# A change to a kernel

A Trainium2 kernel in Tile. Each change is traced through the code before it is run; then its result is given, and at the end why.

## The inputs

From the reference program:

~~~python
D_MODEL = 1024
BATCH = 1
SEQ = 1024
DEPTH = 1
D_CONV = D_MODEL
CONV_A_WIDTH = 3
GDN_HEADS = D_MODEL // 128
HEAD_K = 128
HEAD_V = 128
KEY_DIM = GDN_HEADS * HEAD_K
VAL_DIM = GDN_HEADS * HEAD_V
CONV_QKV_WIDTH = 5
N_DIR = 2
CHUNK = 64
NORM_EPS = 1e-6
L2_EPS = 1e-6
SPLITS = (D_CONV, D_CONV, D_CONV, D_CONV,
          KEY_DIM, KEY_DIM, VAL_DIM, VAL_DIM,
          N_DIR * GDN_HEADS, N_DIR * GDN_HEADS,
          D_MODEL, D_MODEL)
N_IN = sum(SPLITS)
kernel_name = "hybrid_conv_gdn_bidir_adaln"
_drawn_inputs = setup_inputs
def setup_inputs(seed: int = 0) -> dict:
    key = jax.random.key(seed)
    ks = jax.random.split(key, 16)
    f32 = jnp.float32
    x = jax.random.normal(ks[0], (BATCH, SEQ, D_MODEL), f32)
    c = jax.random.normal(ks[1], (BATCH, D_MODEL), f32)
    w_ada = jax.random.normal(ks[2], (DEPTH, D_MODEL, 3 * D_MODEL), f32) * D_MODEL ** -0.5
    b_ada = jax.random.normal(ks[3], (DEPTH, 3 * D_MODEL), f32) * 0.02
    norm_w = 1.0 + 0.01 * jax.random.normal(ks[4], (DEPTH, D_MODEL), f32)
    w_in = jax.random.normal(ks[5], (DEPTH, D_MODEL, N_IN), f32) * D_MODEL ** -0.5
    conv_a_w = jax.random.normal(ks[6], (DEPTH, CONV_A_WIDTH, D_CONV), f32) * CONV_A_WIDTH ** -0.5
    conv_qkv_w = jax.random.normal(ks[7], (DEPTH, CONV_QKV_WIDTH, 2 * KEY_DIM + VAL_DIM), f32) * CONV_QKV_WIDTH ** -0.5
    a_log = jnp.log(jax.random.uniform(ks[8], (DEPTH, N_DIR, GDN_HEADS), f32, 1.0, 16.0))
    dt = jnp.exp(jax.random.uniform(ks[9], (DEPTH, N_DIR, GDN_HEADS), f32,
                                    float(np.log(1e-3)), float(np.log(1e-1))))
    dt_bias = dt + jnp.log(-jnp.expm1(-dt))
    gdn_norm_w = 1.0 + 0.01 * jax.random.normal(ks[10], (DEPTH, HEAD_V), f32)
    w_pa = jax.random.normal(ks[11], (DEPTH, D_CONV, D_MODEL), f32) * D_CONV ** -0.5
    w_pb = jax.random.normal(ks[12], (DEPTH, VAL_DIM, D_MODEL), f32) * VAL_DIM ** -0.5
    w_o = jax.random.normal(ks[13], (DEPTH, D_MODEL, D_MODEL), f32) * D_MODEL ** -0.5
    final_norm_w = 1.0 + 0.01 * jax.random.normal(ks[14], (D_MODEL,), f32)
    return {"x": x, "c": c, "w_ada": w_ada, "b_ada": b_ada, "norm_w": norm_w, "w_in": w_in,
            "conv_a_w": conv_a_w, "conv_qkv_w": conv_qkv_w, "a_log": a_log, "dt_bias": dt_bias,
            "gdn_norm_w": gdn_norm_w, "w_pa": w_pa, "w_pb": w_pb, "w_o": w_o,
            "final_norm_w": final_norm_w}
def setup_inputs(seed=0):
    import zlib
    import numpy as np
    out = dict(_drawn_inputs(seed))
    spreads = {}
    factors = {'norm_w': 5.217, 'gdn_norm_w': 64.0, 'final_norm_w': 33.173, 'a_log': 8.0, 'dt_bias': 8.0}
    for name, (base, spread) in spreads.items():
        noise = np.random.default_rng([zlib.crc32(name.encode()), seed]).standard_normal(out[name].shape)
        drawn = base * np.exp(spread * noise) if base else spread * noise
        out[name] = __import__('jax').numpy.asarray(drawn.astype(out[name].dtype))
    for name, factor in factors.items():
        out[name] = (out[name] * factor).astype(out[name].dtype)
    return out
~~~

## The kernel

This version passes the check below. Parts that the changes do not touch are left out, as marked.

~~~python
from contextlib import ExitStack, contextmanager
import concourse.bass as bass
import concourse.tile as tile
from concourse import mybir
from concourse._compat import with_exitstack
from concourse.masks import make_identity
F32 = mybir.dt.float32
F32R = mybir.dt.float32r
AF = mybir.ActivationFunctionType
ALU = mybir.AluOpType
PSUM = bass.MemoryType.PSUM
DRAM = bass.MemoryType.DRAM
P = 128
T = 1024
KT = 8
H = 8
NC = 8
# ... lines 18 to 25 stand in the diff
XS = 'apvapvav'
EV = 'vvva'
# ... lines 28 to 33 stand in the diff
        self.key, self.ready, self.left, self.after = (prio, seq), 0.0, 0, []
class Slot:
    def __init__(self):
        self.read, self.write, self.fill = {}, {}, {}
        self.reads, self.writes, self.fills = [], [], []
class Scheduler:
    WINDOW = 3.413
    def __init__(self, pe):
        self.pe, self.t, self.prio, self.seq = pe, 0.0, 2, 0
        self.where, self.count, self.slots = {}, {}, {}
        self.free, self.queue, self.table, self.waiting = {}, {}, None, 0
        self.done, self.held, self.busy = set(), set(), {}
    @contextmanager
    def priority(self, n):
        before, self.prio = self.prio, n
# ... lines 49 to 52 left out
    def after(self, engine, *ends):
        return max((t + self.hop(e, engine) for d in ends for e, t in d.items()), default=0.0)
# ... lines 55 to 66 left out
        slot = self.where.get(name, name)
# ... lines 68 to 79 left out
        op.fill = fill
# ... lines 81 to 101 left out
        load = 1.28 if op.table and op.table != self.table else 0.0
        self.table = op.table or self.table
        op.issue()
        self.free[op.engine] = at + op.cost + load
# ... lines 106 to 162 left out
        elif what in ("matmul", "transpose"):
# ... lines 164 to 178 left out
    def run(self, streams):
        live = [[g, next(g)] for g in streams]
        while live or self.waiting:
# ... lines 182 to 185 left out
                    while s[1][0] in ("need", "tile", "free", "mark") and self.ready(*s[1]) is not None:
# ... lines 187 to 207 left out
            else:
                assert engine is not None, "streams wait for each other"
# ... lines 210 to 212 left out
class Engine:
    def __init__(self, sched, name, engine):
        self._sched, self._name, self._engine = sched, name, engine
# ... lines 216 to 225 left out
    def __getattr__(self, op):
        real = getattr(self._engine, op)
        def call(*args, **kw):
            aps = [x for x in args if isinstance(x, bass.AP)]
            outs = aps[:1] + [kw[k] for k in ("out", "accum_out") if k in kw]
            ins = aps[1:] + [v for k, v in kw.items() if k not in ("out", "accum_out") and isinstance(v, bass.AP)]
            outs = [o for o in outs if o is not None]
# ... lines 233 to 237 left out
def block(ctx: ExitStack, tc: tile.TileContext, x, cT, wada, wadag, badaT, nwT, win, wab, cva, cvq,
          alog, dtb, gnw, wpa, wpb, wo, fnw, out, dbg=None):
    nc = tc.nc
    sched = Scheduler(nc.tensor)
    V, S, G, Q = (Engine(sched, n, e) for n, e in (("dve", nc.vector), ("act", nc.scalar), ("pool", nc.gpsimd),
                                                   ("dma", nc.sync)))
# ... lines 244 to 250 stand in the diff
    pc = pool("pc", 2, space=PSUM)
    po = pool("po", 2, space=PSUM)
    ident = cp.tile([P, P], F32, name="ident")
    make_identity(nc, ident)
# ... lines 255 to 259 left out
    cva_t = cp.tile([P, 8, 3], F32, name="cva_t")
    gnw_t = cp.tile([P, 1], F32, name="gnw_t")
    sc_t = cp.tile([P, KT], F32, name="sc_t")
    badaT_t = cp.tile([P, 24], F32, name="badaT_t")
    gcol = cp.tile([P, KT], F32, name="gcol")
# ... lines 265 to 272 stand in the diff
    m_d = dr.tile([8, P, T], F32, name="m_d")
    def ch(c, w=P):
        return slice(w * c, w * c + w)
# ... lines 276 to 281 left out
    def free(ps):
        return "free", ps
    def tile_of(pl, shape, tag, name, bufs, dtype=F32):
        return "tile", pl, shape, tag, name, bufs, dtype
# ... lines 286 to 297 stand in the diff
            yield from kmul(ps, weights[name], k, half)
        return ps
    def load_weights(pl, src, name, tag="w", spare=None):
        hi = yield tile_of(pl, [P, KT * P], f"{tag}hi", f"wh_{name}", 2, F32R)
        lo = yield tile_of(pl, [P, KT * P], f"{tag}lo", f"wl_{name}", 2, F32R)
        for q in range(2):
            if spare is None:
                raw = yield tile_of(wp, [P, 512], "wraw", f"wr_{name}_{q}", 2)
            else:
                if q == 0:
                    whole = yield staged(spare, f"wr_{name}")
                raw = whole[:, ch(q, 512)]
# ... lines 310 to 313 left out
        weights[name] = hi, lo
        yield "mark", ("w", name)
    def loader(i=0, n=None):
        while n is None or i < n:
            yield "need", ("want", i)
            if wanted[i] is None:
                return
            yield from load_weights(wp, *wanted[i])
            i += 1
    def want(src, name):
# ... lines 324 to 338 stand in the diff
    G.memset(maskB, 0.0)
    G.affine_select(out=maskF, in_=maskF, pattern=[[1, P]], compare_op=ALU.is_ge, fill=NEG,
                    base=0, channel_multiplier=-1)
# ... lines 342 to 351 stand in the diff
    negeg = gc_.tile([P, 16, NC], F32, name="negeg")
    eg, esuf, gl = exps[:, 0], exps[:, 1], exps[:, 2]
    with tc.tile_pool(name="st", bufs=1) as st:
        cT_t = st.tile([P, KT], F32, name="cT_t")
# ... lines 356 to 365 left out
        G.affine_select(out=triF, in_=ones, pattern=[[1, P]], compare_op=ALU.is_ge, fill=0.0,
                        base=0, channel_multiplier=-1)
        G.affine_select(out=triB, in_=ones, pattern=[[-1, P]], compare_op=ALU.is_ge, fill=0.0,
                        base=0, channel_multiplier=1)
        lowh = st.tile([P, P], F32, name="lowh")
        G.affine_select(out=lowh, in_=ones, pattern=[[0, P]], compare_op=ALU.is_ge, fill=0.0,
                        base=63, channel_multiplier=-1)
# ... lines 373 to 378 left out
        V.tensor_tensor(sufB, ones, triB, ALU.subtract)
        V.tensor_tensor(triBc, lowh, sufB, ALU.subtract)
        selab = st.tile([64, 32], F32, name="selab")
        V.tensor_tensor(selab, ident[0:64, 0:32], ident[0:64, 32:64], ALU.add)
# ... lines 383 to 389 stand in the diff
        wab1 = st.tile([P, KT, P], F32R, name="wab1")
        wab2 = st.tile([P, KT, P], F32R, name="wab2")
        G.memset(wab1.bitcast(F32), 0.0)
        G.memset(wab2.bitcast(F32), 0.0)
# ... lines 394 to 397 left out
        def load_x(t):
            xt = yield tile_of(st, [P, T], "xt", f"xt{t}", 8)
# ... lines 400 to 419 left out
            acc = yield tile_of(st, [P, 2, 256], "acc", f"acc{k}", 3)
# ... lines 421 to 449 left out
                        tiles.append((yield tile_of(st, [P, T], "xt", f"wada{k}_{j}", 8)))
# ... lines 451 to 457 left out
        def norm_x():
            nb = 0
            for t in range(8):
                yield "need", ("xl", t)
                xt = xts[t]
                for q in range(2):
                    ps = yield get(pc, f"xtp{t}_{q}", xt)
                    for k in range(4):
                        yield tr(ps[:, ch(k)], xt[:, ch(4 * q + k)])
                    dst, srcp = xnT[:, 4 * q : 4 * q + 4, ch(t)], ps.rearrange("p (k t) -> p k t", k=4)
                    with urgent():
                        if EV[nb % len(EV)] == "a":
                            S.activation(dst, srcp, AF.Copy)
                        else:
                            V.tensor_copy(dst, srcp)
                    yield free(ps)
                    nb += 1
                yield "mark", ("x", t)
            yield "mark", "x"
        def modulate():
            psm = yield get(pg, "psm")
            for k in range(KT):
                yield "need", ("ada", k)
                for j in range(2):
                    for i in range(2):
                        yield mm(psm[:, 2 * k + j : 2 * k + j + 1], sums[k][:, i, ch(j)], ones[:, 0:1],
                                 start=i == 0, stop=i == 1)
                with urgent():
                    V.scalar_tensor_tensor(mod[:, 2 * k : 2 * k + 1], psm[:, 2 * k : 2 * k + 1], bp1[:, k : k + 1],
                                           nw_t[:, k : k + 1], ALU.add, ALU.mult)
                    V.tensor_tensor(mod[:, 2 * k + 1 : 2 * k + 2], psm[:, 2 * k + 1 : 2 * k + 2],
                                    badaT_t[:, k : k + 1], ALU.add)
                yield "mark", ("mod", k)
# ... lines 491 to 497 stand in the diff
                    hlo.append((yield staged(f"hlo{k}", f"hlo{k}", F32R)))
                n = 2 if k < SPLIT else 1
                for half in range(n):
                    for t in range(8 * half // n, 8 * (half + 1) // n):
                        yield "need", ("x", t)
# ... lines 503 to 509 stand in the diff
                                                                 hhi[k][:, sl].bitcast(F32), ALU.subtract)
                    for i in range(half, half + 3 - n):
                        yield "mark", ("h", k, i)
        abTs = []
        def first_weights():
            for n, name, spare in ((K0, "k0", "hlo5"), (Q0, "q0", "hhi4"), (V0, "v0", "hlo4")):
                yield "need", name
                yield from load_weights(wp if n == V0 else st, win[n], name, "w" if n == V0 else "f", spare)
            yield want(win[K0 + 1], "k1")
        def outer(names):
            banks = {}
            for k in range(KT):
                for half in range(2):
                    yield "need", ("h", k, half)
                    for pl, name in names:
                        if (name, half) not in banks:
                            yield "need", ("w", name)
# ... lines 527 to 538 stand in the diff
            for half in range(2):
                ab.append((yield get(pg, f"ab_{half}")))
                sl = ch(half, 512)
                for k in range(KT):
                    yield "need", ("h", k, half)
                    yield mm(ab[half], wab1[:, k, :], hhi[k][:, sl], start=k == 0, stop=False)
                    yield mm(ab[half], wab2[:, k, :], hlo[k][:, sl], start=False, stop=k == KT - 1)
            abT = yield tile_of(st, [P, T], "xt", "abT", 8)
            abTs.append(abT[0:64])
            with urgent():
                for half in range(2):
                    V.tensor_copy(abT[0:64, ch(half, 512)], ab[half][0:64, :])
                    yield free(ab[half])
            yield "mark", "ab"
# ... lines 553 to 564 stand in the diff
            V.tensor_scalar(ea, ea, -1.0, None, ALU.mult)
            abT = abTs[0]
            abp = yield get(pg, "abp", abT)
# ... lines 568 to 570 left out
            sp = (yield tile_of(st, [P, T], "xt", "sp", 8)).rearrange("p (i a c) -> p i a c", i=8, c=NC)
            xs, ax, e_, z_, z2, pl, g = (sp[:, i] for i in range(7))
# ... lines 573 to 591 left out
            gf, gb = (g[:, 8 * d : 8 * d + 8, :].rearrange("p a c -> p (a c)") for d in range(2))
# ... lines 593 to 599 left out
            ps = yield get(pg, "rows_ps", gcm, exps)
            rowsT = yield tile_of(st, [P, T], "xt", "rowsT", 8)
            for i, (src, dst) in enumerate(((gcm, gr_d), (eg, er_d))):
                yield tr(ps[:, ch(i)], src.rearrange("p a c -> p (a c)"))
# ... lines 604 to 610 stand in the diff
    et2 = gp.tile([P, 256], F32, name="et2")
    def big(tag, name, bufs=1):
        return tile_of(gp, [P, T], tag, name, bufs)
    def conv5(xp, ct, dst):
        V.tensor_scalar(dst, xp[:, 0:T], cvq_t[:, ct, 0:1], None, ALU.mult)
# ... lines 616 to 629 stand in the diff
        dst = yield big(tag, f"{name}T{h}", bufs)
# ... lines 631 to 637 stand in the diff
            ps = yield from product_of(f"{name}{j}", half)
# ... lines 639 to 654 stand in the diff
        if h >= 2:
            yield ("need", ("chain_e", h - 2))
        kT = tiles["k", h]
        ktok = yield big("ktok", f"ktok{h}", 2)
        kss = yield tile_of(gp, [P, 5, NC], "kss", f"kss{h}", 2)
        cols = yield tile_of(gp, [P, 3, 2, NC], "cols", f"cols{h}", 2)
        D = []
# ... lines 662 to 664 left out
        N = []
# ... lines 666 to 668 left out
        for half in range(2):
# ... lines 670 to 690 left out
        for half in range(2):
# ... lines 692 to 725 left out
        ghead[h] = dict(kT=kT, ktok=ktok, A=D, D=D, N=N, N3=N3, Vb=Vb, bk=bk, wk=wk, sk=kss[:, 3])
# ... lines 727 to 732 left out
        kT, D = gh["kT"], gh["D"]
        qT = tiles["q", h]
# ... lines 735 to 739 left out
        for half in range(2):
# ... lines 741 to 747 left out
        for half in range(2):
# ... lines 749 to 762 left out
        vp = gh["vp"] = yield big("vp", f"vp{h}", 2)
        vT, sk = tiles["v", h], gh["sk"]
        for half in range(2):
# ... lines 766 to 773 left out
    def chain(h):
# ... lines 775 to 778 left out
        kT, ktok, A, N, N3, Vb, bk, wk = (gh[n] for n in ("kT", "ktok", "A", "N", "N3", "Vb", "bk", "wk"))
# ... lines 780 to 793 left out
        pairs = ((0, 0, 1), (0, 2, 3), (1, 3, 2), (1, 1, 0))
# ... lines 795 to 846 left out
        qg, qss, vp = gh["qg"], gh["qss"], gh["vp"]
# ... lines 848 to 855 left out
        seen = [0] * NC
# ... lines 857 to 901 left out
        os_ = vp
        for half in range(2):
# ... lines 904 to 911 left out
        G.tensor_tensor(oss[:, 2], oss[:, 1], pos_half[:, 0:8], ALU.pow)
        for c in range(NC):
            V.tensor_scalar(os_[:, ch(c)], os_[:, ch(c)], oss[:, 2, c : c + 1], None, ALU.mult)
        yield ("mark", ("chain_e", h))
# ... lines 916 to 923 stand in the diff
                yield tr(ps[:, ch(cc)], os_[:, ch(4 * half + cc)])
            V.scalar_tensor_tensor(sz[:, ch(half, 512)], ps, gnw_t[:, 0:1], sz[:, ch(half, 512)], ALU.mult, ALU.mult)
            yield free(ps)
        Q.dma_start(yb_d[h], sz)
# ... lines 928 to 958 stand in the diff
            for n in job[3]:
                yield "need", n
            yield "need", ("w", job[1])
# ... lines 962 to 972 stand in the diff
            lo = wp.tile([P, KT * P], F32R, tag="wlo", name=f"wl_{name}")
            for q in range(2):
                raw = wp.tile([P, 512], F32, tag="wraw", name=f"wr_{name}_{q}")
                Q.dma_start(raw, src[:, ch(q, 512)])
                S.activation(hi[:, ch(q, 512)], raw, AF.Copy)
                G.tensor_tensor(lo[:, ch(q, 512)], raw, hi[:, ch(q, 512)].bitcast(F32), ALU.subtract)
        return hi, lo
    def product(w, mhi, mlo, half, name):
        ps = bank((pp, pg)[half], f"pp_{name}_{half}")
        for k in range(KT):
            wh, wl = (t[:, ch(k)] for t in w)
            sl = ch(half, 512)
            PE.matmul(ps, wh, mhi[k][:, sl], start=k == 0, stop=False)
            PE.matmul(ps, wh, mlo[k][:, sl], start=False, stop=False)
# ... lines 987 to 1064 stand in the diff
            raw = wp.tile([P, 512], F32, tag="wraw", name=f"wor{n}_{k}")
            Q.dma_start(raw, wo[:, k, ch(n, 512)])
        if n == 0:
            hi, lo = (fp.tile([P, 512], F32R, name=f"wo{p}{k}") for p in "hl")
        elif k < 4:
            if k % 2 == 0:
                pair[:] = [wp.tile([P, T], F32R, tag=f"w{p}", name=f"wo{p}{k}_1") for p in ("hi", "lo")]
            hi, lo = (t[:, ch(k % 2, 512)] for t in pair)
        else:
            hi, lo = (ep.tile([P, 512], F32R, name=f"wo{p}{k}_1") for p in "hl")
        S.activation(hi, raw, AF.Copy)
# ... lines 1076 to 1082 stand in the diff
            Q.dma_start(m, m_d[j])
            sg = ms.tile([P, T], F32, tag="sg", name=f"sgb{j}")
            Q.dma_start(sg, sgb_d[j])
            for half in range(2):
                ps = product(w, bhi, blo, half, f"pb{j}")
                sl = ch(half, 512)
                V.tensor_tensor(sg[:, sl], ps, sg[:, sl], ALU.mult)
                G.tensor_tensor(m[:, sl], m[:, sl], sg[:, sl], ALU.add)
                S.activation(mhi[j][:, sl], m[:, sl], AF.Copy)
# ... lines 1092 to 1098 stand in the diff
    for half in range(2):
        ps = bank((pc, po)[half], f"gbc{half}")
        for jj in range(4):
            j = 4 * half + jj
# ... lines 1103 to 1108 left out
    def out_product(n, t, lo, hi, pl):
        w = hi - lo
        ps = bank(pl, f"fo{n}_{t}_{lo}")[:, 0:w]
        for k in range(KT):
            wh, wl = (a[:, lo:hi] for a in wos[n][k])
# ... lines 1114 to 1116 left out
        sl = slice(512 * n + lo, 512 * n + hi)
# ... lines 1118 to 1150 left out
    V.tensor_scalar(yf[:, 0:512], yf[:, 0:512], ss[4], None, ALU.mult)
    for q, half in ((Q, 0), (nc.scalar, 1)):
        q.dma_start(out[0, ch(7), ch(half, 512)], yf[:, ch(half, 512)])
def layout(inputs):
# ... lines 1155 to 1163 stand in the diff
    ada = cols(f("w_ada")[0]).reshape(24, P, 8, P)
    return {
        "x": np.ascontiguousarray(f("x")),
        "cT": np.ascontiguousarray(f("c")[0].reshape(8, P).T),
        "wada": np.ascontiguousarray(np.concatenate([ada[8:16], ada[0:8]], axis=3)),
# ... lines 1169 to 1175 stand in the diff
        "alog": np.ascontiguousarray(f("a_log")[0].reshape(1, 16)),
        "dtb": np.ascontiguousarray(f("dt_bias")[0].reshape(1, 16)),
        "gnw": np.ascontiguousarray(f("gdn_norm_w")[0].reshape(P, 1)),
        "wpa": cols(f("w_pa")[0]),
# ... lines 1180 to 1183 left out
def build(nc, arrays, dbg=None, **kw):
    aps = {n: nc.dram_tensor(f"in_{n}", a.shape, mybir.dt.from_np(a.dtype), kind="ExternalInput").ap()
           for n, a in arrays.items()}
    out = nc.dram_tensor("out_0_dram", (1, 1024, 1024), F32, kind="ExternalOutput").ap()
    with tile.TileContext(nc, **kw) as tc:
        block(tc, *aps.values(), out, **({"dbg": dbg} if dbg else {}))
# ... lines 1190 to 1196 stand in the diff
    return r.results[0]["out_0_dram"]
~~~

## The check

Each version is built for the chip and then run in the instruction-level simulator with its race detector on. The run must end, and the outputs must be finite and agree with the reference within bounds. A version can fail by a data race, a semaphore race, a deadlock, NaN or inf, wrong values, a read of memory that it has not written, or a refusal by the build. The simulator fills memory that was never written with NaN and refuses most reads of bytes that still belong to an earlier tile. Tile gives a tile its slot at its first write; tiles of one tag take their slots in the order in which the code first writes them, while other ready work may be reordered; a deadlock over slots is found when the kernel is built.

## Change 1, to the kernel above

~~~diff
--- before.py
+++ after.py
@@ -18,8 +18,9 @@
 EPS = 1e-6
 NEG = -1.0e4
 A_BG, A_CG, A_X, A_Z, Q0, K0, V0, Z0, G_A, G_B = (8 * i for i in range(10))
-START = 6
 RESERVE = 4
+TAIL = 2
+AHEAD = 5
 HOPS = {'same': 0.15, 'other': 0.2, 'from pe': 0.4, 'to pe': 0.35}
 ORDER = "x0 b x1 x2 x3 k0 a0 x4 x5 x6 x7 q0 a1 v0 a2 a3 a4 a5 a6 a7".split()
 SPLIT = 2
@@ -28,6 +29,7 @@
 LW = "gg"
 ADA = (0, 1)
 LO_POOL = (2, 5)
+KORDER = (0, 2, 4, 6, 1, 3, 5, 7)
 class Op:
     def __init__(self, engine, issue, cost, extra, table, prio, seq):
         self.engine, self.issue, self.cost, self.extra, self.table = engine, issue, cost, extra, table
@@ -244,7 +246,6 @@
     def pool(name, bufs, **kw):
         return ctx.enter_context(tc.tile_pool(name=name, bufs=bufs, **kw))
     cp = pool("cp", 1)
-    wp = pool("wp", 2)
     dr = pool("dr", 1, space=DRAM)
     pp = pool("pp", 2, space=PSUM)
     pg = pool("pg", 2, space=PSUM)
@@ -265,8 +266,10 @@
     one = cp.tile([P, 1], F32, name="one")
     G.memset(one, 1.0)
     sga_d = dr.tile([8, P, T], F32, name="sga_d")
-    sza_d = dr.tile([8, P, T], F32, name="sza_d")
     sgb_d = dr.tile([8, P, T], F32, name="sgb_d")
+    sz_d = dr.tile([8, P, T], F32, name="sz_d")
+    y_d = dr.tile([8, P, T], F32, name="y_d")
+    raw_d = dr.tile([4, P, T], F32, name="raw_d")
     yb_d = dr.tile([8, P, T], F32, name="yb_d")
     gr_d = dr.tile([16, T], F32, name="gr_d")
     er_d = dr.tile([16, T], F32, name="er_d")
@@ -286,12 +289,12 @@
     def urgent():
         return sched.priority(0)
     def kmul(ps, w, k, half):
-        wh, wl = (t[:, ch(k)] for t in w)
+        wh, wl = (t[:, ch(KORDER.index(k))] for t in w)
         sl = ch(half, 512)
         yield mm(ps, wh, hhi[k][:, sl], start=k == 0, stop=False)
         yield mm(ps, wh, hlo[k][:, sl], start=False, stop=False)
         yield mm(ps, wl, hhi[k][:, sl], start=False, stop=k == KT - 1)
-    weights, wanted, early = {}, [], {}
+    weights, wanted = {}, []
     def product_of(name, half, pl=pp):
         ps = yield get(pl, f"pp_{name}_{half}", weights[name][0])
         for k in range(KT):
@@ -324,15 +327,19 @@
         wanted.append(None if src is None else (src, name))
         return "mark", ("want", len(wanted) - 1)
     ctx.enter_context(tc.manual_schedule(engines={nc.tensor.engine}))
+    gc_ = ctx.enter_context(tc.tile_pool(name="gc", bufs=1))
     hctx = ctx.enter_context(ExitStack())
     hp = hctx.enter_context(tc.tile_pool(name="hp", bufs=1))
     hhi = [hp.tile([P, T], F32R, name=f"hhi{k}") for k in range(4)]
     hlo = [hp.tile([P, T], F32R, name=f"hlo{k}") for k in range(4)]
     def staged(tag, name, dtype=F32):
         return tile_of(hp, [P, T], tag, name, 1, dtype)
-    gctx = ctx.enter_context(ExitStack())
-    gctx.enter_context(tc.manual_schedule(engines={e.engine for e in (nc.vector, nc.scalar, nc.gpsimd, nc.sync)}))
-    gc_ = gctx.enter_context(tc.tile_pool(name="gc", bufs=1))
+    others = {e.engine for e in (nc.vector, nc.scalar, nc.gpsimd, nc.sync)}
+    xr = tc.tile_pool(name="xr", bufs=1, side="right")
+    xnT = xr.__enter__().tile([P, KT, T], F32, name="xnT")
+    sctx = ExitStack()
+    wp = sctx.enter_context(tc.tile_pool(name="wp", bufs=2))
+    sctx.enter_context(tc.manual_schedule(engines=others))
     maskF = gc_.tile([P, P], F32, name="maskF")
     maskB = gc_.tile([P, P], F32, name="maskB")
     G.memset(maskF, 0.0)
@@ -342,10 +349,6 @@
     G.affine_select(out=maskB, in_=maskB, pattern=[[-1, P]], compare_op=ALU.is_ge, fill=NEG,
                     base=0, channel_multiplier=1)
     masks = (maskF, maskB)
-    xpads = [gc_.tile([P, T + 4], F32, name=f"xpad{i}") for i in range(2)]
-    for xp in xpads:
-        G.memset(xp[:, 0:2], 0.0)
-        G.memset(xp[:, T + 2 : T + 4], 0.0)
     gcm = gc_.tile([P, 16, NC], F32, name="gcm")
     beta = gc_.tile([P, 16, NC], F32, name="beta")
     exps = gc_.tile([P, 3, 16, NC], F32, name="exps")
@@ -383,7 +386,6 @@
         ea = st.tile([P, 16], F32, name="ea")
         bp1 = st.tile([P, KT], F32, name="bp1")
         ones_c = ones[:, 0:1]
-        xnT = st.tile([P, KT, T], F32, name="xnT")
         mod = st.tile([P, 16], F32, name="mod")
         wabr = st.tile([P, KT, 32], F32, name="wabr")
         Q.dma_start(wabr, wab)
@@ -491,7 +493,7 @@
             yield free(psm)
         def hidden():
             for k in range(KT):
-                hx = yield tile_of(st, [P, T], "hx", f"hx{k}", 2)
+                hx = xnT[:, k]
                 if k > 3:
                     yield "need", ("w", "v0")
                     hhi.append((yield staged(f"hhi{k}", f"hhi{k}", F32R)))
@@ -503,7 +505,7 @@
                     yield "need", ("mod", k)
                     sl = ch(half, T // n)
                     with urgent():
-                        V.tensor_scalar(hx[:, sl], xnT[:, k, sl], mod[:, 2 * k : 2 * k + 1], mod[:, 2 * k + 1 : 2 * k + 2],
+                        V.tensor_scalar(hx[:, sl], hx[:, sl], mod[:, 2 * k : 2 * k + 1], mod[:, 2 * k + 1 : 2 * k + 2],
                                         ALU.mult, ALU.add)
                         S.activation(hhi[k][:, sl], hx[:, sl], AF.Copy)
                         (G if k in LO_POOL else V).tensor_tensor(hlo[k][:, sl], hx[:, sl],
@@ -527,12 +529,16 @@
                             banks[name, half] = yield get(pl, f"{name}_{half}")
                         yield from kmul(banks[name, half], weights[name], k, half)
             return banks
+        def spill(i, banks, name):
+            t = yield tile_of(st, [P, T], "xt", f"raw{i}", 8)
+            for half in range(2):
+                S.activation(t[:, ch(half, 512)], banks[name, half], AF.Copy)
+                yield free(banks[name, half])
+            Q.dma_start(raw_d[i], t)
         def first_products():
             banks = yield from outer(((po, "k0"), (pp, "q0")))
             for i, name in enumerate(("k0", "q0")):
-                for half in range(2):
-                    S.activation(xpads[i][:, 2 + 512 * half : 514 + 512 * half], banks[name, half], AF.Copy)
-                    yield free(banks[name, half])
+                yield from spill(i, banks, name)
         def decay_product():
             yield "need", "x"
             ab = []
@@ -553,12 +559,11 @@
         def next_products():
             yield "need", "x"
             banks = yield from outer(((pc, "v0"),))
-            early["v0"] = [banks["v0", half] for half in range(2)]
-            yield want(win[Q0 + 1], "q1")
+            yield from spill(2, banks, "v0")
             yield "need", ("w", "k1")
-            early["k1"] = []
             for half in range(2):
-                early["k1"].append((yield from product_of("k1", half, po)))
+                banks["k1", half] = yield from product_of("k1", half, po)
+            yield from spill(3, banks, "k1")
         def decays():
             yield "need", "ab"
             S.activation(ea, alog_t, AF.Exp)
@@ -604,7 +609,170 @@
                 S.activation(rowsT[:, ch(i)], ps[:, ch(i)], AF.Copy)
                 Q.dma_start(dst.rearrange("a (c p) -> (a c) p", c=NC), rowsT[:, ch(i)])
             yield free(ps)
-        sched.run([loads(), modulate(), hidden(), norm_x(), first_products(), decay_product(), decays(), next_products(), first_weights(), loader(0, 2)])
+        sched.run([loads(), modulate(), hidden(), norm_x(), first_products(), decay_product(), decays(), next_products(), first_weights(), loader(0, 1)])
+    sctx.close()
+    NV, NS, NG, NQ, PE = nc.vector, nc.scalar, nc.gpsimd, nc.sync, nc.tensor
+    def bank(pl, name):
+        return pl.tile([P, 512], F32, tag="b", name=name)
+    tctx = ExitStack()
+    tp = tctx.enter_context(tc.tile_pool(name="tp", bufs=1, reuse_waits="tile"))
+    bw = tctx.enter_context(tc.tile_pool(name="bw", bufs=1, reuse_waits="tile"))
+    SUMS = ("T2", "T1", "T3", "T4")
+    hop = {}
+    for i, n in enumerate(SUMS):
+        hop[n] = [[tp.tile([P, 512], F32R, name=f"{n}{p}{m}") for p in "hl"] for m in range(4)]
+    for n, odd, half in (("B11", 0, 0), ("B21", 1, 0), ("B22", 1, 1)):
+        hop[n] = [[t[2 * m + odd][:, ch(half, 512)] for t in (hhi, hlo)] for m in range(4)]
+    lows = 0
+    for m in range(4):
+        b11, b12, b21, b22 = (xnT[:, 2 * m + odd, ch(half, 512)] for odd in range(2) for half in range(2))
+        NV.tensor_tensor(b11, b12, b11, ALU.subtract)
+        NV.tensor_tensor(b12, b22, b12, ALU.subtract)
+        NV.tensor_tensor(b22, b22, b11, ALU.subtract)
+        NV.tensor_tensor(b21, b21, b22, ALU.subtract)
+        for n, t in zip(SUMS, (b22, b11, b12, b21)):
+            hi, lo = hop[n][m]
+            NS.activation(hi, t, AF.Copy)
+            (NG if lows % 3 == 2 else NV).tensor_tensor(lo, t, hi.bitcast(F32), ALU.subtract)
+            lows += 1
+    xr.__exit__(None, None, None)
+    bt = tctx.enter_context(tc.tile_pool(name="bt", bufs=1, reuse_waits="tile", side="right"))
+    RHS = {"S2": "T2", "A11": "B11", "S1": "T1", "S3": "T3", "A12": "B21", "A22": "T4", "S4": "B22"}
+    BANK = {"S2": pg, "A11": pp, "S1": pc, "S3": pg, "A12": pp, "A22": pg, "S4": pc}
+    class Pair:
+        def __init__(self, name, srcs, consume):
+            self.name, self.srcs, self.consume = name, srcs, consume
+            self.raw, self.ops, self.banks, self.u = {}, {}, {}, {}
+        def load(self):
+            for b, a in ((1, 0), (1, 1), (0, 0), (0, 1)):
+                t = self.raw[b, a] = bw.tile([P, 512], F32, tag="raw", name=f"wr_{self.name}{b}{a}", bufs=8)
+                NQ.dma_start(t, self.srcs[b][:, ch(a, 512)])
+        def prep(self, n):
+            raw = self.raw
+            if n == "S2":
+                self.load()
+            for s, (x, y) in {"S1": ((1, 0), (1, 1)), "S2": ("S1", (0, 0)), "S3": ((0, 0), (1, 0)),
+                              "S4": ((0, 1), "S2")}.items():
+                if s == n or (n == "S2" and s == "S1"):
+                    t = bw.tile([P, 512], F32, tag="sum", name=f"{s}_{self.name}", bufs=4)
+                    NV.tensor_tensor(t, raw[x], raw[y], ALU.add if s == "S1" else ALU.subtract)
+                    raw[s] = t
+            t = raw[n if n[0] == "S" else (int(n[1]) - 1, int(n[2]) - 1)]
+            hi = bw.tile([P, 512], F32R, tag="hi", name=f"wh{n}_{self.name}", bufs=AHEAD + 1)
+            lo = bw.tile([P, 512], F32R, tag="lo", name=f"wl{n}_{self.name}", bufs=AHEAD + 1)
+            NS.activation(hi, t, AF.Copy)
+            NG.tensor_tensor(lo, t, hi.bitcast(F32), ALU.subtract)
+            self.ops[n] = hi, lo
+        def product(self, n):
+            pl = BANK[n]
+            first = pl not in self.banks
+            if first:
+                self.banks[pl] = bank(pl, f"ps_{self.name}_{n}")
+            ps = self.banks[pl]
+            hi, lo = self.ops.pop(n)
+            for m in range(4):
+                mh, ml = hop[RHS[n]][m]
+                for i, (w, r) in enumerate(((hi, mh), (hi, ml), (lo, mh))):
+                    PE.matmul(ps, w[:, ch(m)], r, start=first and m == i == 0, stop=m == 3 and i == 2,
+                              skip_group_check=True)
+            self.after(n, ps)
+        def after(self, n, ps):
+            u = self.u
+            with tc.high_priority():
+                if n in ("A11", "S3"):
+                    for k, pl in (("e1", pp), ("u2", pg)) if n == "A11" else (("u3", pg),):
+                        u[k] = bt.tile([P, 512], F32, tag=k, name=f"{k}_{self.name}", bufs=1)
+                        if k == "e1":
+                            NS.activation(u[k], self.banks[pl], AF.Copy)
+                        else:
+                            NV.tensor_tensor(u[k], self.banks[pl], u["e1"], ALU.add)
+                if n == "S3":
+                    self.consume(1, 1, self.banks[pc], u["u3"])
+                elif n == "A12":
+                    self.consume(0, 0, ps, None)
+                elif n == "A22":
+                    self.consume(1, 0, ps, u["e1"])
+                elif n == "S4":
+                    self.consume(0, 1, ps, u["u2"])
+    def stored(name, j0, dst, func):
+        outs = {}
+        def consume(b, half, ps, add):
+            if b not in outs:
+                outs[b] = [bt.tile([P, T], F32, tag="out", name=f"{name}{j0 + b}", bufs=3), 0]
+            o, sl = outs[b][0], ch(half, 512)
+            if add is not None:
+                NV.tensor_tensor(o[:, sl], ps, add, ALU.add)
+                ps = o[:, sl]
+            NS.activation(o[:, sl], ps, func)
+            outs[b][1] += 1
+            if outs[b][1] == 2:
+                NQ.dma_start(dst[j0 + b], o)
+        return Pair(f"{name}{j0}", (win[DST[name] + j0], win[DST[name] + j0 + 1]), consume)
+    DST = {"ga": G_A, "gb": G_B, "z": Z0, "bg": A_BG, "ax": A_X, "cg": A_CG, "az": A_Z}
+    xps = [bt.tile([P, T + 2], F32, name=f"axp{b}") for b in range(2)]
+    for t in xps:
+        NG.memset(t[:, 0:1], 0.0)
+        NG.memset(t[:, T + 1 : T + 2], 0.0)
+    accs = {}
+    def mixed(name, j0):
+        seen = [0, 0]
+        def summed(ps, add, b, half):
+            if add is None:
+                return ps
+            t = bt.tile([P, 512], F32, tag="tmp", name=f"t_{name}{j0}{b}{half}", bufs=2)
+            NV.tensor_tensor(t, ps, add, ALU.add)
+            return t
+        def consume(b, half, ps, add):
+            x, sl = xps[b][:, 1 + 512 * half : 513 + 512 * half], ch(half, 512)
+            seen[b] += 1
+            if name == "bg":
+                if add is None:
+                    NS.activation(x, ps, AF.Copy)
+                else:
+                    NV.tensor_tensor(x, ps, add, ALU.add)
+                return
+            if name == "az":
+                t = bt.tile([P, 512], F32, tag="tmp", name=f"t_{name}{j0}{b}{half}", bufs=2)
+                if add is not None:
+                    NV.tensor_tensor(t, ps, add, ALU.add)
+                    ps = t
+                NS.activation(t, ps, AF.Silu)
+            else:
+                t = summed(ps, add, b, half)
+            if name == "ax":
+                NV.tensor_tensor(x, t, x, ALU.mult)
+                if seen[b] == 2:
+                    acc = accs[b] = bt.tile([P, T], F32, tag="out", name=f"acc{j0 + b}", bufs=3)
+                    NV.tensor_scalar(acc, xps[b][:, 0:T], cva_t[:, j0 + b, 0:1], None, ALU.mult)
+                    for i in range(1, 3):
+                        NV.scalar_tensor_tensor(acc, xps[b][:, i : i + T], cva_t[:, j0 + b, i : i + 1], acc,
+                                                ALU.mult, ALU.add)
+                return
+            a = accs[b]
+            NV.tensor_tensor(a[:, sl], t, a[:, sl], ALU.mult)
+            if name == "az" and seen[b] == 2:
+                NQ.dma_start(y_d[j0 + b], a)
+        return Pair(f"{name}{j0}", (win[DST[name] + j0], win[DST[name] + j0 + 1]), consume)
+    pairs = [stored("ga", j, sga_d, AF.Sigmoid) for j in range(0, 8, 2)]
+    pairs += [stored("gb", j, sgb_d, AF.Sigmoid) for j in range(0, 8 - TAIL, 2)]
+    pairs += [stored("z", j, sz_d, AF.Silu) for j in range(0, 8 - TAIL, 2)]
+    pairs += [mixed(n, j) for j in range(0, 8, 2) for n in ("bg", "ax", "cg", "az")]
+    steps = [(p, n) for p in pairs for n in RHS]
+    for i in range(-AHEAD, len(steps)):
+        if i + AHEAD < len(steps):
+            with tc.high_priority():
+                p, n = steps[i + AHEAD]
+                p.prep(n)
+        if i >= 0:
+            p, n = steps[i]
+            p.product(n)
+    tctx.close()
+    wp = tc.tile_pool(name="wp2", bufs=2, reuse_waits="tile", side="right")
+    wp = ctx.enter_context(wp)
+    gctx = ExitStack()
+    gctx.enter_context(tc.manual_schedule(engines=others))
+    V, S, G, Q = (Engine(sched, n, e) for n, e in (("dve", nc.vector), ("act", nc.scalar), ("pool", nc.gpsimd),
+                                                   ("dma", nc.sync)))
     gp = gctx.enter_context(tc.tile_pool(name="gp", bufs=1, reuse_waits="tile"))
     junk = gp.tile([P, P], F32, name="sqj")
     E2 = gp.tile([P, 32, 32], F32, name="E2")
@@ -616,14 +784,20 @@
         for j in range(1, 5):
             V.scalar_tensor_tensor(dst, xp[:, j : j + T], cvq_t[:, ct, j : j + 1], dst, ALU.mult, ALU.add)
         S.activation(dst, dst, AF.Silu)
+    xpads = [gp.tile([P, T + 4], F32, name=f"xpad{i}") for i in range(2)]
+    for xp in xpads:
+        G.memset(xp[:, 0:2], 0.0)
+        G.memset(xp[:, T + 2 : T + 4], 0.0)
     npad = [0]
     tiles = {}
     def conv(h, name, ct0, tag, bufs, ready=None):
         xp = xpads[npad[0] % 2]
         npad[0] += 1
-        for half in range(2):
-            if ready is None or ready:
-                ps = ready[half] if ready else (yield from product_of(f"{name}{h}", half))
+        if ready is not None:
+            Q.dma_start(xp[:, 2 : T + 2], raw_d[ready])
+        else:
+            for half in range(2):
+                ps = yield from product_of(f"{name}{h}", half)
                 with urgent():
                     S.activation(xp[:, 2 + 512 * half : 514 + 512 * half], ps, AF.Copy)
                 yield free(ps)
@@ -631,7 +805,7 @@
         conv5(xp, ct0 + h, dst)
         tiles[name, h] = dst
         yield "mark", (name, h)
-    def activated(name, j, dst_d, func):
+    def activated(name, j, dst, func):
         xp = xpads[npad[0] % 2]
         npad[0] += 1
         for half in range(2):
@@ -639,16 +813,8 @@
             with urgent():
                 S.activation(xp[:, 2 + 512 * half : 514 + 512 * half], ps, func)
             yield free(ps)
-        Q.dma_start(dst_d[j], xp[:, 2 : T + 2])
-    def silu_z(h):
-        sz = yield big("tmp", f"sz{h}", 2)
-        for half in range(2):
-            ps = yield from product_of(f"z{h}", half)
-            with urgent():
-                S.activation(sz[:, ch(half, 512)], ps, AF.Silu)
-            yield free(ps)
-        tiles["z", h] = sz
-        yield "mark", ("z", h)
+        Q.dma_start(dst[j], xp[:, 2 : T + 2])
+        yield "mark", (name, j)
     ghead = {}
     def prep_k(h):
         yield ("need", ("k", h))
@@ -916,8 +1082,11 @@
         yield ("mark", ("chain", h))
     def head_out(h):
         yield ("need", ("chain", h))
-        yield ("need", ("z", h))
-        sz, os_ = tiles["z", h], ghead[h]["vp"]
+        if h >= 8 - TAIL:
+            yield ("need", ("z", h))
+        os_ = ghead[h]["vp"]
+        sz = yield big("sz", f"sz{h}", 1)
+        Q.dma_start(sz, sz_d[h])
         for half in range(2):
             ps = yield get(po, f"otp{h}_{half}", os_)
             for cc in range(4):
@@ -928,31 +1097,23 @@
         yield ("mark", ("out", h))
     def fill():
         jobs = []
-        for h in range(H):
-            if h > 1:
-                jobs.append((K0 + h, f"k{h}", conv(h, "k", 8, "kT", 3), [("chain_e", h - 3)] if h >= 3 else []))
-            if h > 1:
-                jobs.append((Q0 + h, f"q{h}", conv(h, "q", 0, "qT", 3), [("chain_e", h - 3)] if h >= 3 else []))
-            if h:
-                jobs.append((V0 + h, f"v{h}", conv(h, "v", 16, "tmp", 2), [("pq", h - 1)]))
-                jobs.append((Z0 + h - 1, f"z{h - 1}", silu_z(h - 1), [("out", h - 2)] if h > 1 else []))
-        jobs.append((Z0 + H - 1, f"z{H - 1}", silu_z(H - 1), [("out", H - 2)]))
-        gates = [(G_A + j, f"ga{j}", activated("ga", j, sga_d, AF.Sigmoid), []) for j in range(8)]
-        gates += [(G_B + j, f"gb{j}", activated("gb", j, sgb_d, AF.Sigmoid), []) for j in range(8)]
-        gates += [(A_Z + j, f"az{j}", activated("az", j, sza_d, AF.Silu), []) for j in range(8)]
-        mains, total = len(jobs), len(gates)
+        for h in range(1, H):
+            for name, row, ct0, tag, bufs in (("k", K0, 8, "kT", 3), ("q", Q0, 0, "qT", 3), ("v", V0, 16, "tmp", 2)):
+                if (h, name) != (1, "k"):
+                    needs = [("pq", h - 1)] if name == "v" else [("chain_e", h - 3)] if h >= 3 else []
+                    jobs.append((row + h, f"{name}{h}", conv(h, name, ct0, tag, bufs), needs))
+        spare = [(Z0 + j, f"z{j}", activated("z", j, sz_d, AF.Silu), []) for j in range(8 - TAIL, 8)]
+        spare += [(G_B + j, f"gb{j}", activated("gb", j, sgb_d, AF.Sigmoid), []) for j in range(8 - TAIL, 8)]
         def choose():
-            share = (total - START - RESERVE) * (mains - len(jobs)) / mains + START
-            if gates and jobs and total - len(gates) < int(share):
-                return gates.pop(0)
-            if jobs and (len(gates) <= RESERVE or all(n in sched.done for n in jobs[0][3])):
+            if jobs and (len(spare) <= RESERVE or all(n in sched.done for n in jobs[0][3])):
                 return jobs.pop(0)
-            return gates.pop(0) if gates else None
-        yield from conv(0, "k", 8, "kT", 3, [])
-        yield from conv(0, "q", 0, "qT", 3, [])
-        yield from conv(0, "v", 16, "tmp", 2, early["v0"])
-        yield from conv(1, "k", 8, "kT", 3, early["k1"])
-        job = Q0 + 1, "q1", conv(1, "q", 0, "qT", 3), []
+            return spare.pop(0) if spare else None
+        yield from conv(0, "k", 8, "kT", 3, 0)
+        yield from conv(0, "q", 0, "qT", 3, 1)
+        yield from conv(0, "v", 16, "tmp", 2, 2)
+        yield from conv(1, "k", 8, "kT", 3, 3)
+        job = choose()
+        yield want(win[job[0]], job[1])
         while job:
             after = choose()
             yield want(*((win[after[0]], after[1]) if after else (None, None)))
@@ -962,11 +1123,10 @@
             yield from job[2]
             job = after
     sched.run([chain(h) for h in range(H)] + [head_out(h) for h in range(H)]
-              + [f(h) for h in range(H) for f in (prep_k, prep_q)] + [fill(), loader(2)])
+              + [f(h) for h in range(H) for f in (prep_k, prep_q)] + [fill(), loader(1)])
     gctx.close()
+    hctx.close()
     V, S, G, Q, PE = nc.vector, nc.scalar, nc.gpsimd, nc.sync, nc.tensor
-    def bank(pl, name):
-        return pl.tile([P, 512], F32, tag="b", name=name)
     def wtile(src, name):
         with tc.high_priority():
             hi = wp.tile([P, KT * P], F32R, tag="whi", name=f"wh_{name}")
@@ -987,78 +1147,51 @@
             PE.matmul(ps, wl, mhi[k][:, sl], start=False, stop=k == KT - 1)
         return ps
     yctx = ExitStack()
-    yp = yctx.enter_context(tc.tile_pool(name="yp", bufs=1, reuse_waits="tile", side="right"))
+    yp = yctx.enter_context(tc.tile_pool(name="yp", bufs=1, reuse_waits="tile"))
     yhi = [yp.tile([P, T], F32R, name=f"yhi{k}") for k in range(KT)]
     ylo = [yp.tile([P, T], F32R, name=f"ylo{k}") for k in range(KT)]
-    with tc.tile_pool(name="ap", bufs=2, reuse_waits="tile") as ap:
-        axp = [ap.tile([P, T + 2], F32, name=f"axp{i}", bufs=1) for i in range(2)]
-        for t in axp:
-            G.memset(t[:, 0:1], 0.0)
-            G.memset(t[:, T + 1 : T + 2], 0.0)
-        psm = bank(pc, "psg")
-        gsum = []
-        def gate_column(j):
-            PE.matmul(psm[:, j : j + 1], gsum[j], one)
-            V.tensor_tensor(gcol[:, j : j + 1], psm[:, j : j + 1], badaT_t[:, 16 + j : 17 + j], ALU.add)
+    for k in range(KT):
+        raw = yp.tile([P, T], F32, tag="yr", name=f"yr{k}", bufs=2)
+        Q.dma_start(raw, y_d[k])
+        S.activation(yhi[k], raw, AF.Copy)
+        V.tensor_tensor(ylo[k], raw, yhi[k].bitcast(F32), ALU.subtract)
+    bctx = ExitStack()
+    bp = bctx.enter_context(tc.tile_pool(name="bp", bufs=1, reuse_waits="tile", side="right"))
+    bhi = [bp.tile([P, T], F32R, name=f"bhi{k}") for k in range(KT)]
+    blo = [bp.tile([P, T], F32R, name=f"blo{k}") for k in range(KT)]
+    psm = bank(pc, "psg")
+    gsum = []
+    def gate_column(j):
+        PE.matmul(psm[:, j : j + 1], gsum[j], one)
+        V.tensor_tensor(gcol[:, j : j + 1], psm[:, j : j + 1], badaT_t[:, 16 + j : 17 + j], ALU.add)
+    with tc.tile_pool(name="bs", bufs=2, reuse_waits="tile", side="right") as bs:
         for j in range(8):
-            xp = axp[j % 2]
-            wt = ap.tile([P, KT, P], F32, tag="wadag", name=f"wadag{j}", bufs=1)
+            w = wtile(wpa[j], f"pa{j}")
+            wt = bs.tile([P, KT, P], F32, tag="wadag", name=f"wadag{j}", bufs=1)
             Q.dma_start(wt, wadag[j])
-            bg = ap.tile([P, T], F32, tag="bg", name=f"bg{j}", bufs=1)
-            w = wtile(win[A_BG + j], f"bg{j}")
+            sg = bs.tile([P, T], F32, tag="sg", name=f"sga{j}")
+            Q.dma_start(sg, sga_d[j])
             for half in range(2):
-                ps = product(w, hhi, hlo, half, f"bg{j}")
-                with tc.high_priority():
-                    S.activation(bg[:, ch(half, 512)], ps, AF.Copy)
-            w = wtile(win[A_X + j], f"ax{j}")
-            for half in range(2):
-                ps = product(w, hhi, hlo, half, f"ax{j}")
-                V.tensor_tensor(xp[:, 1 + 512 * half : 513 + 512 * half], ps, bg[:, ch(half, 512)], ALU.mult)
-            acc = ap.tile([P, T], F32, tag="acc", name=f"acc{j}", bufs=2)
-            V.tensor_scalar(acc, xp[:, 0:T], cva_t[:, j, 0:1], None, ALU.mult)
-            for i in range(1, 3):
-                V.scalar_tensor_tensor(acc, xp[:, i : i + T], cva_t[:, j, i : i + 1], acc, ALU.mult, ALU.add)
-            ga = ap.tile([P, P], F32, tag="ga", name=f"ga{j}")
+                ps = product(w, yhi, ylo, half, f"pa{j}")
+                V.tensor_tensor(sg[:, ch(half, 512)], ps, sg[:, ch(half, 512)], ALU.mult)
+            Q.dma_start(m_d[j], sg)
+            ga = bs.tile([P, P], F32, tag="ga", name=f"ga{j}")
             V.tensor_scalar(ga, wt[:, 0, :], sc_t[:, 0:1], None, ALU.mult)
             for d in range(1, KT):
                 V.scalar_tensor_tensor(ga, wt[:, d, :], sc_t[:, d : d + 1], ga, ALU.mult, ALU.add)
             gsum.append(ga)
             if j:
                 gate_column(j - 1)
-            w = wtile(win[A_CG + j], f"cg{j}")
-            for half in range(2):
-                ps = product(w, hhi, hlo, half, f"cg{j}")
-                V.tensor_tensor(acc[:, ch(half, 512)], ps, acc[:, ch(half, 512)], ALU.mult)
-            sz = ap.tile([P, T], F32, tag="az", name=f"az{j}", bufs=1)
-            Q.dma_start(sz, sza_d[j])
-            V.tensor_tensor(acc, acc, sz, ALU.mult)
-            S.activation(yhi[j], acc, AF.Copy)
-            V.tensor_tensor(ylo[j], acc, yhi[j].bitcast(F32), ALU.subtract)
-    hctx.close()
-    bctx = ExitStack()
-    bp = bctx.enter_context(tc.tile_pool(name="bp", bufs=1, reuse_waits="tile"))
-    bhi = [bp.tile([P, T], F32R, name=f"bhi{k}") for k in range(KT)]
-    blo = [bp.tile([P, T], F32R, name=f"blo{k}") for k in range(KT)]
-    with tc.tile_pool(name="bs", bufs=2, reuse_waits="tile") as bs:
-        for j in range(8):
-            w = wtile(wpa[j], f"pa{j}")
-            sg = bs.tile([P, T], F32, tag="sg", name=f"sga{j}")
-            Q.dma_start(sg, sga_d[j])
-            for half in range(2):
-                ps = product(w, yhi, ylo, half, f"pa{j}")
-                V.tensor_tensor(sg[:, ch(half, 512)], ps, sg[:, ch(half, 512)], ALU.mult)
-            Q.dma_start(m_d[j], sg)
-            if j == 0:
-                gate_column(7)
             raw = bs.tile([P, T], F32, tag="raw", name=f"ybr{j}")
             Q.dma_start(raw, yb_d[j])
             S.activation(bhi[j], raw, AF.Copy)
             V.tensor_tensor(blo[j], raw, bhi[j].bitcast(F32), ALU.subtract)
+        gate_column(7)
     yctx.close()
-    mp = ctx.enter_context(tc.tile_pool(name="mp", bufs=1, reuse_waits="tile", side="right"))
+    mp = ctx.enter_context(tc.tile_pool(name="mp", bufs=1, reuse_waits="tile"))
     mhi = [mp.tile([P, T], F32R, name=f"mhi{k}") for k in range(KT)]
     mlo = [mp.tile([P, T], F32R, name=f"mlo{k}") for k in range(KT)]
-    fp = ctx.enter_context(tc.tile_pool(name="fp", bufs=1, reuse_waits="tile", side="right"))
+    fp = ctx.enter_context(tc.tile_pool(name="fp", bufs=1, reuse_waits="tile"))
     wos = [[], []]
     def load_wo(n, k):
         with tc.high_priority():
@@ -1076,7 +1209,7 @@
         G.tensor_tensor(lo, raw, hi.bitcast(F32), ALU.subtract)
         wos[n].append((hi, lo))
     pair = []
-    with tc.tile_pool(name="ms", bufs=1, reuse_waits="tile", side="right") as ms:
+    with tc.tile_pool(name="ms", bufs=1, reuse_waits="tile") as ms:
         for j in range(8):
             w = wtile(wpb[j], f"pb{j}")
             m = ms.tile([P, T], F32, tag="m", name=f"mr{j}")
@@ -1092,7 +1225,7 @@
                 V.tensor_tensor(mlo[j][:, sl], m[:, sl], mhi[j][:, sl].bitcast(F32), ALU.subtract)
             load_wo(0, j)
     bctx.close()
-    ep = ctx.enter_context(tc.tile_pool(name="ep", bufs=1, reuse_waits="tile"))
+    ep = ctx.enter_context(tc.tile_pool(name="ep", bufs=1, reuse_waits="tile", side="right"))
     fnw_t = ep.tile([P, T], F32, name="fnw_t")
     nc.scalar.dma_start(fnw_t, fnw.to_broadcast([P, T]))
     gate_b = ep.tile([P, T], F32, name="gate_b")
@@ -1155,9 +1288,10 @@
     import numpy as np
     def f(name):
         return np.asarray(inputs[name])
-    def cols(w):
+    def cols(w, order=tuple(range(8))):
         d, n = w.shape
-        return np.ascontiguousarray(w.reshape(8, P, n // P, P).transpose(2, 1, 0, 3).reshape(n // P, P, 8 * P))
+        blocks = w.reshape(8, P, n // P, P)[list(order)]
+        return np.ascontiguousarray(blocks.transpose(2, 1, 0, 3).reshape(n // P, P, 8 * P))
     w_in = f("w_in")[0]
     ab = w_in[:, 8192:8224]
     order = np.concatenate([w_in[:, :8192], w_in[:, 8224:]], axis=1)
@@ -1169,7 +1303,7 @@
         "wadag": ada[16:24],
         "badaT": np.ascontiguousarray(f("b_ada")[0].reshape(24, P).T),
         "nwT": np.ascontiguousarray(f("norm_w")[0].reshape(8, P).T),
-        "win": cols(order),
+        "win": cols(order, KORDER),
         "wab": np.ascontiguousarray(ab.reshape(8, P, 32).transpose(1, 0, 2)),
         "cva": np.ascontiguousarray(f("conv_a_w")[0].reshape(3, 8, P).transpose(2, 1, 0)),
         "cvq": np.ascontiguousarray(f("conv_qkv_w")[0].reshape(5, 24, P).transpose(2, 1, 0)),
@@ -1190,7 +1324,7 @@
 def kernel(**inputs):
     import concourse.bacc as bacc
     from concourse.bass_utils import run_bass_kernel_spmd as _run
-    nc = bacc.Bacc("TRN2", target_bir_lowering=False, num_devices=1)
+    nc = bacc.Bacc("TRN2", target_bir_lowering=False, num_devices=1, dynamic_dma_scratch_size=1024)
     arrays = layout(inputs)
     build(nc, arrays, schedule_with_timeline_sim=True)
     r = _run(nc, [{f"in_{n}": a for n, a in arrays.items()}], core_ids=[0])
~~~

### Trace

1. Hunks in order.
- Constants: `START` goes; `TAIL=2`, `AHEAD=5`, `KORDER` come.
- `wp` leaves the top level; DRAM tiles `sz_d`, `y_d`, `raw_d[4]` replace `sza_d`.
- `kmul` indexes weights by `KORDER.index(k)`; `layout` permutes `win` with `KORDER`.
- `gc_` opens before `hp`; `xnT` moves to the right-side pool `xr`; `wp` moves into `sctx`; `xpads` move to `gp`.
- `hidden` modulates `xnT[:, k]` in place.
- `spill` sends k0, q0, v0, k1 to `raw_d` through tag `xt`; `loader(0, 1)`.
- New middle phase: pools `tp`, `bw`, `bt`; seven-product `Pair` on banks `pg`, `pp`, `pc`.
- `wp2`, new `gctx`; `conv` reads `raw_d`; `head_out` reads `sz_d` through new tag `sz`; `fill` rewritten; `loader(1)`.
- Tail: `yhi`/`ylo` from `y_d`; the gate column moves; pool sides swap; DMA scratch 1024.

2. Weight order. Position i of `win` holds block `KORDER[i]`, so block k sits at `KORDER.index(k)`: k=1 gives 4, k=6 gives 3. `ch(0,512)` holds even k, `ch(1,512)` odd k. `raw[b,a]` is output tile b, parity a, and block m is k=2m+a, matching `t[2 * m + odd]`. `product` in the tail uses only `wpa`, `wpb`, which keep plain order.

3. In-place sums. b11←B12−B11 (T1); b12←B22−B12 (T3); b22←B22−T1 (T2); b21←B21−T2. `zip(SUMS, (b22, b11, b12, b21))` with SUMS=(T2,T1,T3,T4) pairs them correctly. The Winograd T4 is T2−B21, so this tile holds −T4, call it T4'. `xnT` holds h in fp32 after `hidden`; the transposes in `norm_x` come before it through the `("x", t)` needs.

4. Weight sums. `(int(n[1]) - 1, int(n[2]) - 1)` makes raw[0,0]=A11, raw[0,1]=A12, raw[1,0]=A21, raw[1,1]=A22. S1=A21+A22, S2=S1−A11, S3=A11−A21, S4=A12−S2. At n="S1" the test `s == n` computes S1 a second time with the same value. That makes five `sum` tiles per pair on four slots. S4 takes the slot of the first S1, whose only reader is S2, and reads S2 in another slot: no cycle.

5. Products, with P1=A11B11, P2=A12B21, P3=S4B22, P5=S1T1, P6=S2T2, P7=S3T3, in `RHS` order:
- S2: pg=P6. A11: pp=P1; e1=P1; u2=P6+P1. S1: pc=P5.
- S3: pg=P6+P7; u3=pg+e1; `consume(1,1,pc,u3)`=P1+P6+P7+P5=C22.
- A12: pp=P1+P2=C11, `consume(0,0)`.
- A22: pg=P6+P7+A22·T4', plus e1, which is U3−P4=C21, `consume(1,0)`; the sign from step 3 fits.
- S4: pc=P5+P3, plus u2, which is C12, `consume(0,1)`.
All four quadrants are the Winograd identities.

6. Accumulation. Does a resumed group overwrite? `start=first and m == i == 0` fires once per bank and pair, over all 128 partitions and 512 columns. The Trainium skill, PSUM — Partial Sum Buffer, says `last_mm` has no effect on the bits and a synchronised read in the middle of a group is allowed. Later groups therefore add. Each vector op has one PSUM input. `e1` and `u2` read different banks; GpSimd touches only SBUF tiles in `bw` and `tp`.

7. The mixed branch. bg writes `xps[b]` columns 1..1024, ax multiplies them, and the convolution starts at `seen[b] == 2` (b=1 after A22, b=0 after S4), with pads 0 and T+1 memset. cg and az multiply `accs[b]`, and az stores `y_d[j0+b]`. This equals the removed sequence bg·ax, conv, ·cg, ·silu(az). Tag `out` (3 slots) has two tiles per pair, acc1 then acc0. The next ax needs a slot freed by the az store, which precedes it. `hi`/`lo` have six slots: prep(i+5) reuses the slot of step i−1, already issued on PE. `raw` holds two pairs in eight slots.

8. Want and loader counts. Phase one has a single `want` (k1, index 0) and `loader(0, 1)`. In `fill`, `job = choose()` gives q1 as want 1, and `loader(1)` starts there. `len(spare) <= RESERVE` is 4≤4, so all 20 jobs run first, then z6, z7, gb6, gb7. `head_out(6)` needs `("z", 6)`, which comes after v7. Job needs: k7 and q7 need chain_e4, v7 needs pq6. None of these names `out`. Could `vp` (2 slots) close a cycle? vp6 waits for head_out(4) and vp7 for head_out(5). Neither needs a z mark since h<6. v7 on tag `tmp` waits for the reader of v5, which needs vp5 and so head_out(3). The bodies of `prep_q` and `chain` are left out; the printed needs form no cycle.

9. First writes. `raw_d[0..3]` are written by `spill` before `conv` reads them. `xpads` pads are memset after the move, and `activated` writes only columns 2..T+1. `sz_d[0..5]`, `sga_d[0..7]` and `sgb_d[0..5]` come from `stored`. `sz_d[6..7]` is written in `activated` before its mark, and `head_out` issues its load after the need. Whether the left-out scheduler keeps DRAM write-then-read order between those two DMAs is not printed. Tag `xt` gains four tiles on eight slots, allocated through `tile_of`; the readiness test is left out.

10. Space, KiB per partition. With scratch 1024 about 223 is usable; the Trainium skill, SBUF — State Buffer, gives 224 active.
- Middle phase with `xr`: hp 64 (16 tags×4), xr 32, tp 32 tiles×2=64, bw raw 16+sum 8+hi 12+lo 12=48. Total 208.
- gc: masks 1, gcm, beta, negeg 1.5, exps 1.5, about 4. cp is partly left out.
- After `xr` closes, bt: e1, u2, u3 6, out 12, xps 2×4104 B≈8.06, tmp 4, about 30.1, less than the 32 freed.
- The peak is about 212 plus cp, leaving about 11 for cp; the printed cp tiles are under 1.
- GDN phase: `gp` gains xpads 8 and sz 4, `gc` loses 8, and about 15 is gained from the scratch.
- Tail: yp 64+8, bp 64, wp2 20, bs 4+8+1+8=21, total 177. Later mp 64, fp about 32, bp 64, wp2 20, ms 8 gives 188 plus gc 4 and cp.
Each phase fits on the printed tiles.

11. Pool nesting and the small scratch. Left side: cp, gc, hp, wp/st close, tp/bw close, gp closes, hp closes, yp. Right side: xr closes before bt, bt before wp2, bs, bp, ep. Both are stack order. All printed DMAs use `nc.sync` or `nc.scalar`, hardware queues that need no descriptor ring. `tag="ga"` has 2 slots: ga(j) waits for `gate_column(j-2)`, issued in trip j−1. `psm` keeps one pc slot until `gate_column(7)`.

12. Accuracy. Each sum is formed in fp32 and split into hi and lo with three matmuls, so the Winograd form adds only a small multiple of fp32-level error.

13. Weighing. No fault follows from the printed lines: algebra, indices, slot counts and space all close. The riskiest new access is resumed accumulation into `pg` after the reads for `u2` and `u3`. It is closed by `start=first and m == i == 0` and by Tile ordering accesses to one tile. Residual risks are space in the left-out tiles and slot order under PE's manual schedule. The forecast is a pass.

Verdict before the run: it passes the check (chance of passing: 66 in 100).

### Result

The version deadlocked.

~~~text
DeadlockException: Deadlock detected!
Tile sz1_6770 (needed by I-6778, InstDMACopy from kernel.py::237) is waiting for a slot of tag 'sz' of pool 'gp' (bufs=1); all of that tag's slots are held by sz0_6089.
If the tiles on a line above must be live at the same time, raise bufs= for their tag or give some of them another tag.
  line 1329, in kernel: build(nc, arrays, schedule_with_timeline_sim=True)
  line 1322, in build: with tile.TileContext(nc, **kw) as tc:
~~~

## Trying a fix

The message says that `sz1`, whose first write is the DMA in I-6778, waits for the one slot of tag `sz`, still held by `sz0`. In `head_out` the change added `sz = yield big("sz", f"sz{h}", 1)` and `Q.dma_start(sz, sz_d[h])`, for h<6 behind only `("chain", h)`. The last use of `sz0` is `Q.dma_start(yb_d[h], sz)`, after transposes at which `head_out(0)` is suspended while other streams run. Once chain 1 is marked, `head_out(1)` can put its load on the in-order sync queue before that store; likely the left-out scheduler counts only accesses already traced. The removed jobs gated each z tile with `("out", h - 2)`. A repair must gate the reuse by `("out", h - 1)`. More slots alone would leave the order ungated and cost space.

~~~diff
--- before.py
+++ after.py
@@ -1086,4 +1086,6 @@
             yield ("need", ("z", h))
         os_ = ghead[h]["vp"]
+        if h:
+            yield ("need", ("out", h - 1))
         sz = yield big("sz", f"sz{h}", 1)
         Q.dma_start(sz, sz_d[h])
~~~

The mark `("out", h - 1)` follows the store of the earlier `sz`, so every use of `sz0` is recorded before `sz1` is requested. The new wait points only to an earlier head, and z6 and z7 depend on no later output, so the printed needs stay free of a cycle. No space is added. The remaining risk is a hidden second fault: left-out slot gates, the order of `sz_d` accesses, or later pool space. A pass is more likely than not. Chance of passing: 72 in 100.

The patched version passed the check.

The pass bears out the gate as enough; the patched version was not run on a chip. It cures the slot reuse, and it also writes each head's transposes after the store of the head before. By the printed lines two slots with `("out", h - 2)` would be another mend, space permitting; it was not run. So "A repair must gate the reuse by `("out", h - 1)`" holds for one slot at most. "gated each z tile" is false: z0's job had no need. "More slots alone would leave the order ungated" does not hold at eight slots, one for each head, where no slot is reused; fewer without a gate were not run. What the scheduler counts was guessed, since its readiness test is left out.

## Why change 1 failed

Under `tc.manual_schedule(engines=others)` the sync queue keeps its written order, so a last use of a slot's old tile that is on that queue must be written before a first write of its next one on the same queue. With one slot, that means the store of the previous head comes before the next load. Before the change, `[("out", h - 2)]` on the job of `silu_z(h - 1)` kept that order for z1 to z6, and `[("out", H - 2)]` for z7.

On a chip. The build stops while the instructions are being ordered, so no program exists and nothing reaches a chip.

The trace in hindsight. No step counted slots for `sz`. Step 1 noted "`head_out` reads `sz_d` through new tag `sz`", step 9 checked who writes `sz_d` and when, and step 10 only its 4 KiB.

Step 8 listed the job needs and wrote "None of these names `out`" as reassurance, then tested only `vp` and `tmp`. It never asked what orders the `head_out` streams among themselves. After the change no printed line needs the `out` mark. Other tags are printed with such a guard, for example `("chain_e", h - 3)` for `kT` with 3 slots, while `sz` has one slot, eight streams and none.

Step 13's claim that "slot counts" all close is therefore false, and so is its "No fault follows from the printed lines": the single slot, the eight streams and the missing need are all printed. Its riskiest access, the resumed accumulation into `pg`, is not what the message reports. Step 6's "GpSimd touches only SBUF tiles in `bw` and `tp`" is false too: `NG` also reads the `xnT` tile of `xr` and sets the pads of `xps` in `bt`. All of these are in SBUF, so its point about PSUM stands.

The recounts of 20 jobs, five `sum` tiles, and 208, 177 and 188 KiB hold.

To carry over. When a tile allocation moves into a generator that runs as several concurrent streams under a manual schedule, compare the tag's bufs with the number of streams that can reach it, and find the need, or the written order, that puts its first write after the last use of the slot's previous tile. List the needs that vanish with each removed job.
